# A change to a kernel

A Trainium2 kernel in raw Bass. Each change is traced through the code before it is run; then its result is given, and at the end why.

## The inputs

From the reference program:

~~~python
D_MODEL = 1024
BATCH = 1
SEQ = 256
DEPTH = 2
MEM_LEN = 256
HEAD_DIM = 64
SELF_WIDTH = 3 * D_MODEL // 4
N_MOBA_HEADS = SELF_WIDTH // HEAD_DIM
N_DIFF_HEADS = SELF_WIDTH // (2 * HEAD_DIM)
N_MEM_HEADS = 4
MEM_WIDTH = N_MEM_HEADS * HEAD_DIM
A_IN = 3 * SELF_WIDTH + MEM_WIDTH
B_IN = SELF_WIDTH + MEM_WIDTH
D_FF = 4 * D_MODEL
MOBA_BLOCK = 256
MOBA_TOPK = 3
Q_BLOCK = 128
MOBA_Q_CHUNK = 32
ROPE_THETA = 10000.0
EPS = 1e-6
NEG = -1e30
N_A_LAYERS = DEPTH // 2
N_B_LAYERS = DEPTH - N_A_LAYERS
DEPTH_2 = 1
CHUNK = 64
MIX_WIDTH = D_MODEL
A_WIDTH = MIX_WIDTH // 2
B_WIDTH = MIX_WIDTH - A_WIDTH
A_HEADS = A_WIDTH // HEAD_DIM
B_HEADS = B_WIDTH // HEAD_DIM
KV_LATENT = 128
IDX_HEADS = 4
IDX_DIM = 32
TOPK_MAX = 256
NUM_BUCKETS = 32
MAX_DISTANCE = 128
ROPE_BASE = 10000.0
RMS_EPS = 1e-6
GN_EPS = 1e-5
FFN_HIDDEN = ((-(-(8 * D_MODEL) // 3) + 255) // 256) * 256
IN_WIDTH = sum(IN_SIZES)
IN_OFFSETS = [int(o) for o in np.cumsum(IN_SIZES)[:-1]]
def setup_inputs(seed=0):
    out = dict(first_inputs(seed))
    for name, value in second_inputs(seed + 1).items():
        if name != "x":
            out[name + "_2"] = value
    return out
def setup_inputs(seed=0):
    import zlib
    import numpy as np
    out = dict(_drawn_inputs(seed))
    spreads = {}
    factors = {'a_lambda': 3.282,
     'a_mem_norm': 8.0,
     'kv_norm': 4.868,
     'b_norm_attn': 8.0,
     'b_mem_norm': 8.0,
     'q_norm_w_2': 8.0,
     'k_norm_w_2': 8.0,
     'kv_norm_w_2': 6.984,
     'rel_bias_2': 5.981,
     'ret_gn_w_2': 7.887,
     'ret_gn_b_2': 6.938,
     'norm2_w_2': 4.229}
    for name, (base, spread) in spreads.items():
        noise = np.random.default_rng([zlib.crc32(name.encode()), seed]).standard_normal(out[name].shape)
        drawn = base * np.exp(spread * noise) if base else spread * noise
        out[name] = __import__('jax').numpy.asarray(drawn.astype(out[name].dtype))
    for name, factor in factors.items():
        out[name] = (out[name] * factor).astype(out[name].dtype)
    return out
~~~

## The kernel

This version passes the check below. Parts that the changes do not touch are left out, as marked.

~~~python
from contextlib import ExitStack
import math
import numpy as np
import concourse.bass as bass
from concourse import mybir
F32 = mybir.dt.float32
F32R = mybir.dt.float32r
BF16 = mybir.dt.bfloat16
ACT = mybir.ActivationFunctionType
ALU = mybir.AluOpType
AX_X = mybir.AxisListType.X
P = 128
TOK = 256
NT = TOK // P
D = 1024
KT = D // P
DH = 64
COLS = 512
UK = 4
RING = 4
FRING = 3
AHEAD = 3
SELF = 768
# ... lines 24 to 36 left out
Q_QB, Q_KA, Q_IK, Q_C = 16, 20, 21, 22
# ... lines 38 to 42 left out
SMALL = 292
GAINS = ["a_mem_norm", "b_mem_norm", "a_norm_attn", "a_norm_mlp", "kv_norm", "b_norm_attn",
# ... lines 45 to 69 left out
def build(nc, A, out):
    UNITS = []
    def unit(w, rows, cols, nk=UK):
# ... lines 73 to 78 left out
        else:
            at, parts = 0, []
# ... lines 81 to 87 left out
    def chunk_units(w, cols):
        return [unit(w, h * UK * P, cols) for h in range(2)]
    STEPS = []
    count = Step()
    count.t, count.hi, count.chunk, count.s, count.o, count.item, count.resid = 0, 0, 0, 0, 0, 0, 0
    count.rstd, count.rope, count.exp, count.relu2, count.osq, count.ss = 0, 0, 0, 0, 0, 0
    count.decayed, count.w, count.dots = 0, 0, 0
    free = {}
    def add(kind):
        st = Step()
        st.kind = kind
        STEPS.append(st)
        return st
    ctx = ExitStack()
    with ctx:
# ... lines 103 to 106 left out
        raw = sb("raw", [P, RING, UK * COLS])
        whi = sb("whi", [P, RING, UK * COLS], F32R)
        wlo = sb("wlo", [P, RING, UK * COLS], F32R)
        x = sb("x", [P, NT, D])
        set_hi = [sb(f"set{i}_hi", [P, KT, TOK], F32R) for i in range(2)]
        set_lo = [sb(f"set{i}_lo", [P, KT, TOK], F32R) for i in range(2)]
        o_nat = sb("o_nat", [P, NT, D])
        zq = sb("zq", [P, 2, NT, COLS])
        rt = sb("rope_tmp", [P, 2, COLS])
        qk = sb("qk", [P, 24, TOK])
        v = sb("v", [P, NT, SELF])
        e = sb("e", [P, 2, COLS])
        wT = sb("wT", [P, 2, COLS])
        memkv = sb("memkv", [P, 2, COLS])
        rope1 = sb("rope1_sb", [P, NT, 4 * 32])
        rope2 = sb("rope2_sb", [P, NT, 4 * 32])
# ... lines 123 to 130 left out
        qkn = sb("qkn", [P, 2, DH])
        wukv = sb("wukv", [P, 2, DH])
        dec = sb("dec", [P, NT, 16])
        selmask = sb("selmask", [P, NT, TOK], BF16)
        stat = sb("stat", [P, STATS])
        newton = sb("newton", [P, 2, 16])
        minus_half = sb("minus_half", [P, 16])
        junk1 = sb("junk1", [P, P], BF16)
        rel8 = sb("rel8", [32, 8])
        mem_nat = o_nat
        hidden = zq[:, 0, :, :]
        zs = o_nat[:, 0, 0:2 * SMALL].rearrange("p (t n) -> p t n", t=2)
        sn = o_nat[:, 1, 0:768].rearrange("p (t b n) -> p t b n", t=2, b=3)
        relu_dots = wT[:, :, :].rearrange("p a b -> p (a b)").rearrange("p (h n) -> p h n", h=4)
        score = [o_nat[:, 0, 840:968], o_nat[:, 0, 584:840]]
        work = o_nat[:, 1, 768:1024]
        btoep = [memkv[:, :, :].rearrange("p a b -> p (a b)").rearrange("p (h n) -> p h n", h=4),
                 set_lo[1][:, 0:4, :].bitcast(F32)]
        fgb = qk[:, 16:20, :].rearrange("p a b -> p (a b)")
        gn = zq[:, 0, :, :]
        junk = wT[:, :, :].rearrange("p a b -> p (a b)").bitcast(BF16).rearrange("p (t n) -> p t n", t=NT)
        lamrow = rt[:, 0, 0:256].rearrange("p (a b d) -> p a b d", a=2, b=2)
        lamprod = rt[:, 0, 256:384].rearrange("p (a d) -> p a d", a=2)
        onehot = e[0:32, 0, :]
        biasvec = e[0:8, 1, :]
        grow = [qk[0:len(group) * KT, 23 - i, 0:P] for i, group in enumerate((GAINS[:FIRST], GAINS[FIRST:]))]
        headq = qk[:, 0:16, :].rearrange("p (b c) n -> p b c n", c=2)
        ncol = [0]
        def col(n):
            ncol[0] += n
            assert ncol[0] <= STATS, ncol
            return stat[:, ncol[0] - n:ncol[0]]
        pb = lambda n: ctx.enter_context(nc.psum_tensor(n, [P, COLS], F32))
        Pb = [pb(f"proj{i}") for i in range(2)]
        Tb = [pb(f"turn{i}") for i in range(2)]
        Sb = [pb(f"score{i}") for i in range(2)]
# ... lines 167 to 177 left out
        chunk_evac = sem("chunk_evac")
# ... lines 179 to 194 left out
        sel_done = sem("sel_done")
        kava_done = sem("kava_done")
# ... lines 197 to 204 left out
        ob_done = sem("ob_done")
        sum_done = sem("sum_done")
# ... lines 207 to 228 left out
        def turn_operand(src, half, gains, ready, set_free, cols=None):
            st = add("turn_operand")
            st.src, st.half, st.gains, st.ready, st.set_free = src, half, gains, ready, set_free
            st.use, st.hi = [t_use(), t_use()], count.hi
            count.hi += 2
            return st.use
        split_next = [0]
        def split(u):
            while split_next[0] <= u:
                st = add("split")
                st.u = split_next[0]
                split_next[0] += 1
        def multiply(u, lhs, k0, use, bank, start, stop, hold=False, tiles=range(NT)):
            st = add("multiply")
            st.u, st.lhs, st.k0, st.use, st.bank, st.start = u, lhs, k0, use, bank, start
            st.stop, st.freed, st.tiles = stop, [free[bank, t] for t in range(NT)] if start else None, tiles
            if not hold:
                split(u + AHEAD)
        def multiply_around(action, *a):
            multiply(*a, hold=True, tiles=[0])
            done = action()
            multiply(*a, hold=True, tiles=[1])
            return done
        def half_around(action, us, h, lhs, use, bank="P"):
            done = multiply_around(action, us[h], lhs, UK * h, use, bank, h == 0, h == 1)
            split(us[h] + AHEAD)
            return done
        def evacuate(u, pieces, scale, slot_free=None, silu=False, bank="P"):
            st = add("evacuate")
            st.u, st.pieces, st.scale, st.chunk = u, pieces, scale, count.chunk
            st.slot_free, st.silu, st.bank = slot_free, silu, bank
            for t in range(NT):
                free[bank, t] = (chunk_evac, 2 * count.chunk + t + 1)
            count.chunk += 1
            return st
        def rope(slot, n, table):
            st = add("rope")
            st.slot, st.n, st.table, st.chunk, st.rope = slot, n, table, count.chunk, count.rope
            count.rope += 1
            return st
        def turn_heads(src, blocks, pieces, ready):
            st = add("turn_heads")
            st.src, st.blocks, st.pieces, st.ready = src, blocks, pieces, ready
            st.use = [t_use(), t_use()]
            return st.use
        LOW, HIGH, ALL = slice(0, DH), slice(DH, P), slice(0, P)
        tok = lambda t: slice(t * P, (t + 1) * P)
        def pairs(a, first, n):
            return [(ALL, slice(a, a + n), lambda t: qk[:, first:first + n, tok(t)])]
# ... lines 278 to 310 left out
        def mix(it):
            count.w += 1
            it.w = count.w
            st = add("mix")
            st.it = it
        def turn_weights(it):
            it.use = t_use()
            st = add("turn_weights")
            st.it = it
        def attend(it, vneed):
            it.o, it.o_free = o_use()
            it.vneed = vneed
            if it.kind == "diff":
                count.osq += 1
                it.osq = count.osq
            st = add("attend")
            st.it = it
            return it.o + 1
# ... lines 329 to 349 left out
        g_at = lambda name: GAINS.index(name) * KT
        zfree = [None, None]
# ... lines 352 to 360 left out
        def out_units(w, rows=(0, 512)):
            return [unit(w, r, [(c, COLS)]) for r in rows for c in (0, COLS)]
        def mul_chunk_half(us, h, lhs, uses, bank="P", mixed=()):
            multiply(us[h], lhs, UK * h, uses[h], bank, h == 0, h == 1, hold=True)
            for it in mixed:
                mix(it)
            split(us[h] + AHEAD)
# ... lines 368 to 384 left out
        def rope_ready(r):
            return lambda t: (rope_done, 2 * r + t + 1)
        ev = evacuate(memA[1], mem_pieces(0), rs_mem)
# ... lines 388 to 396 left out
        zfree[0] = mkA + 1
# ... lines 398 to 403 left out
        ev = evacuate(vm[1], [((0, 256), lambda t: v[:, t, 512:768]), ((256, 512), lambda t: zq[:, 0, t, 0:256])],
                      rs_x, slot_free=zfree[0])
# ... lines 406 to 410 left out
        zfree[1] = h_use[0] + 1
        multiply(v0[0], 0, 0, x1[0], "P", True, False, hold=True, tiles=[0])
        d = [diff_item(0, 0), diff_item(0, 1)]
        qm_use = turn_heads(zq[:, 0], [0, 1], heads(0, 6, 2), chunk_ready(ev.chunk))[-1]
        zfree[0] = qm_use + 1
        multiply(v0[0], 0, 0, x1[0], "P", True, False, hold=True, tiles=[1])
# ... lines 417 to 420 left out
        mul_chunk_half(v0, 1, 0, x1, mixed=(d[2], d[3]))
        ev = evacuate(v0[1], [((0, 512), lambda t: v[:, t, 0:512])], rs_x)
# ... lines 423 to 427 left out
        mul_chunk_half(qk1, 1, 0, x1, mixed=m[0:2])
# ... lines 429 to 433 left out
        mul_chunk_half(qk2, 0, 0, x1, mixed=m[2:4])
# ... lines 435 to 439 left out
        zfree[1] = h_use[1] + 1
# ... lines 441 to 444 left out
            multiply(memB[h], 1, UK * h, mB[h], "P", h == 0, h == 1, hold=True, tiles=[t])
# ... lines 446 to 448 left out
        zfree[0] = h_use[2] + 1
# ... lines 450 to 465 left out
        ev = evacuate(memB[1], mem_pieces(1), rs_mem, slot_free=zfree[1])
        memB_chunk = ev.chunk
        def finish_attention(w, items, o_half, last_qset_unit, oset, gain, vneed, around):
            ua, ub, uc, ud = out_units(w)
            o1 = turn_operand(o_nat, 0, [(None, oset, 0)], (o_evac, o_half), 2 * last_qset_unit + 2)[-1]
# ... lines 471 to 483 left out
            o2 = multiply_around(lambda: turn_operand(o_nat, 1, [(None, oset, UK)], (o_evac, o_all), 0)[-1],
                                 ub, oset, 0, o1, "S", True, False)
            return out_tail(ub, (uc, oset, UK, o2), (ud, oset, UK, o2), 1 - oset, gain), done
        def out_tail(u, third, fourth, xset, gain):
            multiply(*third, "P", False, True, hold=True)
            r = residual(0, "P", third[0], None)
            split(u + AHEAD)
            a = multiply_around(lambda: turn_operand(x, 0, [(gain, xset, 0)], (resid_done, r.r + 2), 0)[-1],
                                *fourth, "S", False, True)
            r = residual(1, "S", fourth[0], None)
            split(third[0] + AHEAD)
            return a, r
        def memory_keys():
            return turn_heads(zq[:, 1], [0, 1], mem_keys, chunk_ready(memB_chunk))[-1]
        (uses_a, r), mkB = finish_attention(A["a_w_out"][0], d[8:12], o8, qk2[1], 0, g_at("a_norm_mlp"), vneed,
                                            memory_keys)
        zfree[1] = mkB + 1
# ... lines 501 to 542 left out
        a0, r1, last = mlp_end(base, g_at("b_norm_attn"), sc)
# ... lines 544 to 552 left out
        xb = [a0, a1]
# ... lines 554 to 563 left out
        zfree[1] = qm_use + 1
        m = [mem_item(0, 0, qm_use, mkB), mem_item(0, 1, qm_use, mkB)]
        mul_chunk_half(k0, 1, 0, xk, mixed=(m[0], m[1]))
# ... lines 567 to 571 left out
        zfree[0] = q_use + 1
        memV = (chunk_evac, 2 * memB_chunk + 2)
        mul_chunk_half(kv1, 0, 0, xk, mixed=(m[2], m[3]))
        attend(m[0], memV); attend(m[1], memV); turn_weights(m[2]); turn_weights(m[3])
        k_use = turn_heads(zq[:, 1], [0, 1, 2, 3], pairs(0, 16, 4), rope_ready(r2_.rope))[-1]
        zfree[1] = k_use + 1
        attend(m[2], memV); attend(m[3], memV)
# ... lines 579 to 581 left out
        mul_chunk_half(kv1, 1, 0, xk, mixed=(c[0], c[1]))
        ev = evacuate(kv1[1], [((0, 256), lambda t: zq[:, 0, t, 0:256]), ((256, 512), lambda t: v[:, t, 0:256])],
                      rs_b, slot_free=zfree[0])
        v_first = (chunk_evac, 2 * ev.chunk + 2)
        r3_ = rope(0, 256, rope1)
        turn_weights(c[0]); turn_weights(c[1])
        c += [causal_item(1, 0), causal_item(1, 1)]
        mul_chunk_half(v1, 0, 0, xk, mixed=(c[2], c[3]))
        k2_use = turn_heads(zq[:, 0], [0, 1], pairs(0, 20, 2), rope_ready(r3_.rope))[-1]
        zfree[0] = k2_use + 1
        attend(c[0], v_first); attend(c[1], v_first); turn_weights(c[2]); turn_weights(c[3])
        c += [causal_item(2, 0), causal_item(2, 1)]
        mul_chunk_half(v1, 1, 0, xk, mixed=(c[4], c[5]))
        ev = evacuate(v1[1], [((0, 512), lambda t: v[:, t, 256:768])], rs_b)
        v_all = (chunk_evac, 2 * ev.chunk + 2)
        attend(c[2], v_first); attend(c[3], v_first); turn_weights(c[4]); turn_weights(c[5])
        c += [causal_item(3, 0), causal_item(3, 1)]
        attend(c[4], v_all); attend(c[5], v_all)
        mix(c[6]); mix(c[7]); turn_weights(c[6]); turn_weights(c[7])
        c += [causal_item(4, 0), causal_item(4, 1)]
        attend(c[6], v_all); o8 = attend(c[7], v_all)
        mix(c[8]); mix(c[9]); turn_weights(c[8]); turn_weights(c[9])
        c += [causal_item(5, 0), causal_item(5, 1)]
        mix(c[10]); mix(c[11])
        (uses_a, r), _ = finish_attention(A["b_w_out"][0], c[8:12], o8, q0[1], 1, g_at("b_norm_mlp"), v_all,
                                          lambda: None)
        st = add("late_loads")
        st.o, st.e = count.o, ITEMS[-1].exp + 1
        sc, base = mlp(A["b_w_up"][0], A["b_w_down"][0], 0, uses_a, r, g_at("b_norm_mlp"))
        a0, r1, last = mlp_end(base, g_at("norm1_w_2"), sc)
# ... lines 612 to 618 stand in the diff
        xb = [a0, a1]
# ... lines 620 to 641 stand in the diff
            st = add("index_scores")
            st.t, st.n, st.per, st.use, st.banks, st.dots = t, n, per, sn_use, [], count.dots
            st.m8, st.ind = col(8), col(4)
            for b in range(4 // per):
                count.dots += 1
                st.banks.append(s_use((dots_done, count.dots)))
            return st
        def retention_scores(p, after):
            st = add("retention_scores")
            st.p, st.use, st.banks, st.after = p, max(kb_use, qb_use), [], after
            for a in range(2):
                count.decayed += 1
                st.banks.append(s_use((decayed, count.decayed)))
        def retention_out(p):
            st = add("retention_out")
            st.p, st.need = p, vr_need
            st.o, st.o_free = o_use()
            return o_full, st.o + 1
        def idx_item(p, t):
            return scores("idx", p, t, p, qk[:, Q_KA, :], max(ka_use, qa_use))
        def select(ix, first, last):
            st = add("select")
            st.st, st.rounds = ix, (first, last)
        def step(kind, of):
# ... lines 666 to 753 stand in the diff
            n = 2 * FCHUNK
            parts = [(A[nm][0][h * UK * P:(h + 1) * UK * P, j * FCHUNK:(j + 1) * FCHUNK]
                      .rearrange("(k p) n -> p k n", p=P), slice(0, UK), slice(i * FCHUNK, (i + 1) * FCHUNK))
                     for i, nm in enumerate(("w_gate_2", "w_up_2"))]
            un = Step()
            un.n, un.nk, un.parts = n, UK, parts
            UNITS.append(un)
            return len(UNITS) - 1
        def unit_fdown(j):
            return unit(A["w_down_2"][0], j * FCHUNK, [(0, D)], nk=2)
# ... lines 764 to 768 left out
        use1 = multiply_around(lambda: turn_operand(x, 1, [(g_at("norm2_w_2"), 0, UK)], (resid_done, r.r + 2), 0)[-1],
                               fbase, 0, 0, uses_a, "O", True, False)
        split(fbase + AHEAD)
        rs_f = statistics(x, (resid_done, r.r + 2))
        multiply(fbase + 1, 0, UK, use1, "O", False, True)
        for t in range(NT):
            free["O", t] = (relu2_done, count.relu2 + t + 1)
        st = add("ffn")
        st.base, st.uset, st.hset, st.t0, st.hi0 = fbase, 1, 0, count.t, count.hi
        st.relu0, st.rs = count.relu2, rs_f
        st.freed = {b: [free[b, t] for t in range(NT)] for b in "PSO"}
        st = add("store")
        st.u, st.rs, st.r = len(UNITS) - 1, rs_f, count.resid
# ... lines 782 to 798 left out
        def _(sp):
# ... lines 800 to 837 left out
            def load_gains(group):
                names = (GAINS[:FIRST], GAINS[FIRST:])[group]
                for i, g in enumerate(names):
                    g_ap = A[g] if len(A[g].shape) == 1 else A[g][0]
                    sp.dma_start(grow[group][i * KT:(i + 1) * KT, :], g_ap.rearrange("(k p) -> k p", p=P))\
                      .then_inc(gains_landed[group], 16)
            def load_constants():
# ... lines 845 to 853 left out
                for dst, name in ((rope1, "rope1"), (rope2, "rope2"), (dec, "decays")):
                    sp.dma_start(dst[:], A[name].rearrange("(t p) n -> p t n", p=P)).then_inc(consts_landed, 16)
                sp.dma_start(onehot, A["bucket_onehot"]).then_inc(consts_landed, 16)
                sp.dma_start(rel8[:], A["rel_bias_2"]).then_inc(consts_landed, 16)
                sp.dma_start(wukv[:, 0, :], A["w_uk_2"][0]).then_inc(consts_landed, 16)
                sp.dma_start(wukv[:, 1, :], A["w_uv_2"][0]).then_inc(consts_landed, 16)
# ... lines 860 to 867 left out
            while u < N_UNITS:
                if u == 1:
                    load_memory(1)
                if u == 2:
                    sp.dma_start(x[:], A["x"][0].rearrange("(t p) n -> p t n", p=P)).then_inc(x_landed, 16)
# ... lines 873 to 883 left out
            last = STEPS[-1]
            for i, (half, t) in enumerate((c, t) for c in range(2) for t in range(NT)):
                sp.wait_ge(resid_done, last.r + i + 1)
# ... lines 887 to 890 left out
        def _(pool):
# ... lines 892 to 906 left out
            def inverse_of_sums(dst, ss, n, eps=EPS):
                sums[0] += 1
                pool.wait_ge(sum_done, sums[0])
                inverse_rms(dst, ss, n, eps).then_inc(inverse_done, 1)
            def do_rope(st):
                nh = st.n // DH
                for t in range(NT):
                    pool.wait_ge(chunk_evac, 2 * (st.chunk - 1) + t + 1)
                    if st.rope or t:
                        pool.wait_ge(rope_done, 2 * st.rope + t)
# ... lines 917 to 922 left out
                    for i in range(2):
                        sin = st.table[:, t, 64 + 32 * i:96 + 32 * i].unsqueeze(1).broadcast_to([P, nh, DH // 2])
                        last = pool.tensor_tensor(t2[:, :, i, :], zh[:, :, 1 - i, :], sin, ALU.mult)
# ... lines 926 to 928 left out
            for st in STEPS:
# ... lines 930 to 952 left out
                elif st.kind == "rope":
                    do_rope(st)
                elif st.kind == "statistics":
                    pool.wait_ge(ss_done, st.sums + 1)
                    ins = inverse_rms(st.rs, st.ss, D)
                    if st.what == "square":
                        behind(ins)
                        ins = pool.tensor_tensor(st.rs, st.rs, st.rs, ALU.mult)
                    ins.then_inc(rstd_done, 1)
                    if st.what == "final":
                        pool.wait_ge(ss_done, st.sums + 2)
                        behind(inverse_rms(st.r2, st.ss2, D))
                        pool.tensor_tensor(st.rs, st.rs, st.r2, ALU.mult).then_inc(rstd_done, 1)
# ... lines 966 to 971 left out
                elif st.kind == "query_norm":
                    pool.wait_ge(*st.after)
                    for t in range(NT):
                        pool.wait_ge(chunk_evac, 2 * st.chunk + t + 1)
                        pool.tensor_tensor(rt[:, t, :], zq[:, 0, t, :], zq[:, 0, t, :], ALU.mult).then_inc(qsq_done, 1)
# ... lines 977 to 990 stand in the diff
                    pool.wait_ge(yn_done, 1)
                    pool.wait_ge(*st.st.gate)
                    pool.wait_ge(gn_landed, 32)
                    behind(pool.tensor_tensor(y, y, gn[:, 0, :], ALU.mult))
                    behind(pool.tensor_tensor(y, y, gn[:, 1, :], ALU.add))
                    pool.tensor_tensor(y, y, zq[:, 1, 0, :], ALU.mult).then_inc(ob_done, 1)
        @block.scalar
        def _(act):
# ... lines 999 to 1009 left out
            def mlp_chunk(st, j, peel, last=False):
                u0 = st.base + 2 + AHEAD + (4 * peel)
                one = (lambda u: split_hi(u)) if isinstance(j, int) else (lambda u: split_hi_loop(u, j, peel, 4))
                one(u0)
                hidden_hi(st, j, UK, 2)
# ... lines 1015 to 1017 left out
                if last:
                    hidden_hi(st, j + 1, 0, 2)
                one(u0 + 3)
            def relu(multiplied, bank=Pb):
                for t in range(NT):
                    act.wait_ge(mul_done, multiplied + (t + 1))
                    act.activation(hidden[:, t, :], bank[t][:], ACT.Relu).then_inc(relu_done, 1)
            def ffn_chunk(st, j, peel):
                u0 = st.base + 2 + AHEAD + 3 * peel
# ... lines 1027 to 1038 left out
            def silu(st, multiplied, bank=Pb):
# ... lines 1040 to 1046 left out
            for st in STEPS:
# ... lines 1048 to 1080 left out
                elif st.kind == "evacuate":
                    act.wait_ge(rstd_done, st.scale.n_done)
                    for t in range(NT):
                        act.wait_ge(mul_done, 2 * st.u + t + 1)
                        if st.slot_free and t == 0:
                            act.wait_ge(t_full, st.slot_free)
# ... lines 1087 to 1089 left out
                        ins.then_inc(chunk_evac, 1)
# ... lines 1091 to 1128 left out
                elif st.kind == "late_loads":
                    act.wait_ge(o_evac, st.o)
                    act.dma_start(fgb, A["final_norm"].partition_broadcast(P)).then_inc(late_landed, 16)
# ... lines 1132 to 1135 left out
                elif st.kind == "gain_load":
                    act.wait_ge(t_full, st.free)
                    for i, g in enumerate(("ret_gn_w_2", "ret_gn_b_2")):
                        act.dma_start(gn[:, i, :], A[g][0].partition_broadcast(P)).then_inc(gn_landed, 16)
# ... lines 1140 to 1148 left out
                elif st.kind == "shared_kv":
# ... lines 1150 to 1154 left out
                    ins.then_inc(kava_done, 1)
# ... lines 1156 to 1161 left out
                elif st.kind == "ffn":
                    act.wait_ge(rstd_done, st.rs.n_done)
# ... lines 1164 to 1170 left out
        def _(pe):
# ... lines 1172 to 1189 left out
            def turn_gains(group):
                n = (FIRST, len(GAINS) - FIRST)[group] * KT
                pe.wait_ge(gains_landed[group], 16 * (n // KT))
                if group:
                    pe.wait_ge(gain_cols, 1)
                pe.transpose(Sb[gain_s[group] % 2][:, 0:n], grow[group], ident[0:n, 0:n]).then_inc(s_full, 1)
            def turn_bank(n, src, tiles):
                for i, k in enumerate(tiles):
                    for t in range(NT):
                        at = (i * NT + t) * P
# ... lines 1200 to 1203 left out
            def mlp_chunk(st, j, peel, first, last=False):
                u0 = st.base + 2 + 4 * peel
                at = lambda base, per: j * per + (base - per * peel)
                for h in range(2):
                    u = u0 + h
                    pe.wait_ge(lo_done, at(u + 1, 4))
                    for t in range(NT):
                        if h == 0 and first:
                            wait(st.freed["P"][t])
                        elif h == 0:
                            pe.wait_ge(relu2_done, at(st.relu0 + 2 * peel + t + 1, 2))
# ... lines 1215 to 1218 left out
                for c, b in enumerate("SO"):
                    u = u0 + 2 + c
                    pe.wait_ge(lo_done, at(u + 1, 4))
# ... lines 1222 to 1257 left out
            def ffn_chunk(st, j, peel, first, between=None):
                u0 = st.base + 2 + 3 * peel
                at = lambda base, per: j * per + (base - per * peel)
                for h in range(2):
                    u = u0 + h
                    pe.wait_ge(lo_done, at(u + 1, 3))
                    for t in range(NT):
                        if h == 0 and first:
                            wait(st.freed["P"][t])
                        elif h == 0:
                            pe.wait_ge(relu2_done, at(st.relu0 + 2 * peel + t + 1, 2))
# ... lines 1269 to 1272 left out
                pe.wait_ge(lo_done, at(u0 + 3, 3))
                ffn_down(st, u0 + 2, 0, first, False, between)
            for st in STEPS:
# ... lines 1276 to 1307 left out
                elif st.kind == "scores":
# ... lines 1309 to 1311 left out
                    if it.kind == "idx":
                        pe.wait_ge(sel_done, it.t + 1)
                        pe.wait_ge(bias_landed, 32)
                    S = Sb[it.s % 2]
# ... lines 1316 to 1340 left out
                elif st.kind == "attend":
# ... lines 1342 to 1346 left out
                    O = Ob[it.o % 2]
# ... lines 1348 to 1417 left out
        def _(dve):
# ... lines 1419 to 1432 left out
            def relu2(st, j, bank=Pb):
                for t in range(NT):
                    dve.wait_ge(relu_done, j * 2 + (st.relu0 + t + 1))
                    dve.tensor_tensor(hidden[:, t, :], hidden[:, t, :], bank[t][:], ALU.mult).then_inc(relu2_done, 1)
# ... lines 1437 to 1470 left out
            for st in STEPS:
# ... lines 1472 to 1525 left out
                elif st.kind == "scores":
                    it = st.it
                    dve.wait_ge(s_full, it.s + 1)
                    S = Sb[it.s % 2][:, 0:2 * it.n].rearrange("p (c n) -> p c n", c=2)
# ... lines 1530 to 1544 left out
                elif st.kind == "attend":
                    it = st.it
                    O = Ob[it.o % 2][:, 0:P]
                    at = it.pair * P + (SELF if it.kind == "mem" else 0)
# ... lines 1549 to 1560 left out
                elif st.kind == "residual":
                    if st.scale is not None:
                        dve.wait_ge(rstd_done, st.scale.n_done)
                    for t in range(NT):
                        dve.wait_ge(mul_done, 2 * st.u + t + 1)
                        xs = x[:, t, st.half * COLS:(st.half + 1) * COLS]
                        if st.scale is None:
                            ins = dve.tensor_tensor(xs, xs, bank_of[st.bank][t][:], ALU.add)
                        else:
                            ins = dve.scalar_tensor_tensor(out=xs, in0=bank_of[st.bank][t][:],
                                                           scalar=st.scale.rs[:, t:t + 1], in1=xs,
                                                           op0=ALU.mult, op1=ALU.add)
                        ins.then_inc(resid_done, 1)
                elif st.kind == "mlp":
# ... lines 1575 to 1578 left out
                    mlp_chunk(st, CHUNKS - 2, CHUNKS - 2, last=True)
                elif st.kind == "query_norm":
                    for t in range(NT):
                        dve.wait_ge(qsq_done, t + 1)
                        ins = dve.tensor_reduce(st.ss[:, 8 * t:8 * t + 8], heads_view(rt[:, t, :]), AX_X, ALU.add)
                    ins.then_inc(sum_done, 1)
                elif st.kind == "query_scale":
                    wait_inverse()
                    for t in range(NT):
                        z = heads_view(zq[:, 0, t, :])
                        dve.tensor_tensor(z, z, spread(st.st.rs[:, 8 * t:8 * t + 8], DH), ALU.mult).then_inc(qn_done, 1)
                elif st.kind == "small_norm":
                    for t in range(NT):
                        dve.wait_ge(chunk_evac, 2 * st.chunk + t + 1)
                        c = zs[:, t, 0:P]
                        ins = dve.tensor_tensor_reduce(sn[:, t, 2, :], c, c, 1.0, 0.0, ALU.mult, ALU.add,
                                                       st.ss[:, t:t + 1])
                    ins.then_inc(sum_done, 1)
                    for t in range(NT):
                        z = zs[:, t, :]
                        dve.tensor_copy(sn[:, t, 0, :], z[:, P:2 * P])
                        dve.tensor_copy(sn[:, t, 1, :].rearrange("p (r d) -> p r d", r=4),
                                        z[:, 2 * P:2 * P + 32].unsqueeze(1).broadcast_to([P, 4, 32]))
                    wait_inverse()
# ... lines 1603 to 1616 stand in the diff
                            ins = dve.scalar_tensor_tensor(out=sn[:, t, 0, c * DH:(c + 1) * DH], in0=sn[:, t, 1, 0:DH],
                                                           scalar=kv.rs[:, t:t + 1], in1=qkn[:, 0, :],
                                                           op0=ALU.mult, op1=ALU.mult)
                        ins.then_inc(ka_done, 1)
                elif st.kind == "index_sum":
                    ix = st.st
                    t, n = ix.t, ix.n
                    behind(dve.tensor_scalar(ix.ind, zs[:, t, 2 * P + 32:SMALL], IDX_W_SCALE, None, ALU.mult))
                    dve.wait_ge(dots_done, ix.dots + len(ix.banks))
                    sc = score[t]
# ... lines 1627 to 1634 left out
                    behind(dve.memset(sc[0:DH, n - DH:n], BELOW))
                elif st.kind == "select":
                    ix = st.st
                    t, n = ix.t, ix.n
                    bufs = [score[t], work[:, 0:n]]
# ... lines 1640 to 1642 left out
                    if st.rounds[1] == TOPK // MAX8:
                        dve.tensor_scalar(selmask[:, t, 0:n], bufs[0], TAKEN, NEG, ALU.not_equal, ALU.mult)\
                           .then_inc(sel_done, 1)
                elif st.kind == "retention_scores":
                    for a, (s, _) in enumerate(st.banks):
                        dve.wait_ge(s_full, s + 1)
                        n = TOK - a * P
                        dve.wait_ge(*st.after)
# ... lines 1651 to 1654 left out
                            ins = dve.scalar_tensor_tensor(out=dst[:, 0:P], in0=src[:, 0:P],
                                                           scalar=dec[:, a, 8 + h:9 + h], in1=tri[:], op0=ALU.mult,
                                                           op1=ALU.mult)
                            if n > P:
                                ins = dve.tensor_scalar(dst[:, P:n], src[:, P:n], dec[:, a, 8 + h:9 + h], None,
                                                        ALU.mult)
                        ins.then_inc(decayed, 1)
                elif st.kind == "retention_out":
                    dve.wait_ge(o_full, st.o + 1)
                    dve.wait_ge(sel_done, 2)
                    for t in range(NT):
                        at = 512 + st.p * P
                        ins = dve.tensor_tensor(heads_view(o_nat[:, t, at:at + P], 2),
                                                heads_view(Ob[st.o % 2][:, tok(t)], 2),
                                                spread(dec[:, t, 2 * st.p:2 * st.p + 2], DH), ALU.mult)
                    ins.then_inc(o_evac, 1)
                elif st.kind == "group_center":
                    dve.wait_ge(o_evac, st.o)
                    for t in range(NT):
                        y, mu = heads_view(o_nat[:, t, 512:1024]), st.mu[:, 8 * t:8 * t + 8]
# ... lines 1675 to 1686 stand in the diff
                        dve.tensor_tensor(y, y, spread(group.rs[:, 8 * t:8 * t + 8], DH), ALU.mult).then_inc(yn_done, 1)
                elif st.kind == "group_gate":
                    y = o_nat[:, 1, 512:1024]
                    dve.wait_ge(yn_done, 2)
                    dve.wait_ge(*st.st.gate)
                    dve.wait_ge(gn_landed, 32)
                    behind(dve.tensor_tensor(y, y, gn[:, 0, :], ALU.mult))
                    behind(dve.tensor_tensor(y, y, gn[:, 1, :], ALU.add))
                    dve.tensor_tensor(y, y, zq[:, 1, 1, :], ALU.mult).then_inc(ob_done, 1)
# ... lines 1696 to 1702 left out
                elif st.kind == "store":
                    dve.wait_ge(rstd_done, st.rs.n_done)
                    for i, (c, t) in enumerate((c, t) for c in range(2) for t in range(NT)):
                        dve.wait_ge(mul_done, 2 * st.u + i + 1)
                        xs = x[:, t, c * COLS:(c + 1) * COLS]
                        dve.scalar_tensor_tensor(out=xs, in0=bank_of["SO"[c]][t][:], scalar=st.rs.rs[:, t:t + 1],
                                                 in1=xs, op0=ALU.mult, op1=ALU.add).then_inc(resid_done, 1)
def kernel(**inputs):
# ... lines 1711 to 1718 left out
    out = nc.dram_tensor("out_0", (1, TOK, D), F32, kind="ExternalOutput").ap()
    build(nc, aps, out)
    return run_bass_kernel_spmd(nc, [arrays], core_ids=[0]).results[0]["out_0"]
~~~

## The check

Each version is built for the chip and then run in the instruction-level simulator with its race detector on. The run must end, and the outputs must be finite and agree with the reference within bounds. A version can fail by a data race, a semaphore race, a deadlock, NaN or inf, wrong values, a read of memory that it has not written, or a refusal by the build. The simulator fills memory that was never written with NaN and refuses most reads of bytes that still belong to an earlier tile. The race detector takes semaphore waits and drains, with what follows from them, as order. Queue order serves between TensorE's matmuls and transposes, except in the row-tile case below; on another engine it does not order a compute instruction's write after an earlier compute instruction's read, whatever the distance. It also counts as data races, when nothing orders them, two engines on one PSUM bank and 32-partition quadrant, reads included; two matmuls from different row tiles of one tiling mode into one bank and quadrant; and two Pool instructions in which different Q7 cores both read or both write the same 16 partitions, the cores being counted from each operand's start partition. A wait on an engine's compute instruction covers its earlier compute instructions. Most reads of SBUF or PSUM bytes last written under another tensor's name are refused, padding included.

## Change 1, to the kernel above

~~~diff
--- before.py
+++ after.py
@@ -612,7 +612,7 @@
         w = A["w_in_2"][0]
         sm = [unit(w, h * UK * P, [(512, SMALL)]) for h in range(2)]
         at = 512 + SMALL
-        kb, qa, qb, vb, gb = (chunk_units(w, [(c, COLS)]) for c in (at + COLS, 0, at, at + 2 * COLS, at + 3 * COLS))
+        kb, qb, vb, qa, gb = (chunk_units(w, [(c, COLS)]) for c in (at + COLS, at, at + 2 * COLS, 0, at + 3 * COLS))
         a1 = multiply_around(lambda: turn_operand(x, 1, [(g_at("norm1_w_2"), 0, UK)], (resid_done, r1.r + 2), 0)[-1],
                              sm[0], 0, 0, a0, "P", True, False)
         split(sm[0] + AHEAD)
@@ -620,22 +620,23 @@
         add("bias_load").u = last
         rs_2 = statistics(x, (resid_done, r1.r + 2), kind="final", factor=a1 + 1)
         mul_chunk_half(sm, 1, 0, xb)
-        mul_chunk_half(kb, 0, 0, xb, "O")
+        mul_chunk_half(kb, 0, 0, xb, "S")
         ev = evacuate(sm[1], [((0, SMALL), lambda t: zs[:, t, :])], rs_2)
         small = add("small_norm")
         small.chunk, small.ss, small.rs = ev.chunk, col(2), col(2)
-        mul_chunk_half(kb, 1, 0, xb, "O")
-        evacuate(kb[1], [((0, 512), lambda t: zq[:, 1, t, :])], rs_2, slot_free=zfree[1], bank="O")
+        mul_chunk_half(kb, 1, 0, xb, "S")
+        evacuate(kb[1], [((0, 512), lambda t: zq[:, 1, t, :])], rs_2, slot_free=zfree[1], bank="S")
         rk = rope(1, 512, rope2)
-        mul_chunk_half(qa, 0, 0, xb, "S")
+        mul_chunk_half(qb, 0, 0, xb, "O")
         INDEX_BLOCK = [8, 10, 9, 11]
         index_q = lambda h: (lambda t: qk[32 * h:32 * h + 32, INDEX_BLOCK[h]:INDEX_BLOCK[h] + 1, tok(t)])
         def turn_small():
             return turn_heads(sn[:, :, :, :].rearrange("p t b n -> p t (b n)"), [0, 1, 2],
                               [(slice(32 * h, 32 * h + 32), slice(0, 1), index_q(h)) for h in range(4)] +
                               pairs(1, Q_IK, 2), lambda t: (sn_done, t + 1))[-1]
-        sn_use = half_around(turn_small, qa, 1, 0, xb[1], "S")
-        ev = evacuate(qa[1], [((0, 512), lambda t: zq[:, 0, t, :])], rs_2, slot_free=zfree[0], bank="S")
+        sn_use = half_around(turn_small, qb, 1, 0, xb[1], "O")
+        evacuate(qb[1], [((0, 512), lambda t: zq[:, 0, t, :])], rs_2, slot_free=zfree[0], bank="O")
+        rq = rope(0, 512, rope2)
         def index_scores(t):
             n = P * (t + 1)
             per = COLS // n
@@ -666,88 +667,91 @@
             add(kind).st = of
         def tile(us, h, t, use):
             multiply(us[h], 0, UK * h, use[h], "P", h == 0, h == 1, hold=True, tiles=[t])
-        tile(qb, 0, 0, xb)
+        tile(vb, 0, 0, xb)
         i0 = index_scores(0)
         kava = add("shared_kv")
         kava.use, kava.s, kava.ss, kava.rs = sn_use, s_use((kava_done, 1)), col(2), col(2)
         va_need = (kava_done, 1)
         step("index_sum", i0)
-        step("shared_key_norm", kava)
-        qn = add("query_norm")
-        qn.chunk, qn.ss, qn.rs, qn.after = ev.chunk, col(16), col(16), rope_ready(rk.rope)(1)
-        tile(qb, 0, 1, xb)
-        split(qb[0] + AHEAD)
+        step("shared_key_sum", kava)
+        tile(vb, 0, 1, xb)
+        split(vb[0] + AHEAD)
         i1 = index_scores(1)
         kb_use = turn_heads(zq[:, 1], [0, 1, 2, 3], heads(0, 4, 4), rope_ready(rk.rope))[-1]
         zfree[1] = kb_use + 1
         step("index_sum", i1)
-        step("query_scale", qn)
-        tile(qb, 1, 0, xb)
+        tile(vb, 1, 0, xb)
         select(i0, 0, 4)
-        tile(qb, 1, 1, xb)
-        split(qb[1] + AHEAD)
-        evacuate(qb[1], [((0, 512), lambda t: zq[:, 1, t, :])], rs_2, slot_free=zfree[1])
-        rq = rope(1, 512, rope2)
+        step("shared_key_norm", kava)
+        tile(vb, 1, 1, xb)
+        split(vb[1] + AHEAD)
+        ev = evacuate(vb[1], [((0, 512), lambda t: v[:, t, 0:512])], rs_2)
+        vr_need = (chunk_evac, 2 * ev.chunk + 2)
+        qb_use = turn_heads(zq[:, 0], [0, 1, 2, 3], pairs(0, Q_QB, 4), rope_ready(rq.rope))[-1]
+        zfree[0] = qb_use + 1
+        retention_scores(0, rope_ready(rq.rope)(1))
+        tile(qa, 0, 0, xb)
+        r = retention_out(0)
+        retention_scores(1, r)
         select(i0, 4, 8)
+        tile(qa, 0, 1, xb)
+        split(qa[0] + AHEAD)
+        r = retention_out(1)
+        retention_scores(2, r)
         ka_use = turn_heads(sn[:, :, 0, :].rearrange("p t n -> p t n"), [0], pairs(0, Q_KA, 1),
                             lambda t: (ka_done, t + 1))[-1]
+        tile(qa, 1, 0, xb)
+        r = retention_out(2)
+        retention_scores(3, r)
+        select(i1, 0, 8)
+        tile(qa, 1, 1, xb)
+        split(qa[1] + AHEAD)
+        ev = evacuate(qa[1], [((0, 512), lambda t: zq[:, 0, t, :])], rs_2, slot_free=zfree[0])
+        qn = add("query_norm")
+        qn.chunk, qn.ss, qn.rs = ev.chunk, col(16), col(16)
+        qn.after = retention_out(3)
+        step("query_scale", qn)
+        group = add("group_center")
+        group.o, group.mu, group.va, group.rs = qn.after[1], col(16), col(16), col(16)
+        tile(gb, 0, 0, xb)
+        step("group_sum", group)
+        tile(gb, 0, 1, xb)
+        split(gb[0] + AHEAD)
+        tile(gb, 1, 0, xb)
         qa_use = turn_heads(zq[:, 0], [0, 1, 2, 3], heads(0, 0, 4), lambda t: (qn_done, t + 1))[-1]
         zfree[0] = qa_use + 1
         st = add("gain_load")
         st.free = zfree[0]
-        tile(vb, 0, 0, xb)
-        select(i1, 0, 4)
+        step("group_scale", group)
+        tile(gb, 1, 1, xb)
         d = [idx_item(0, 0), idx_item(1, 0)]
-        tile(vb, 0, 1, xb)
         mix(d[0]); mix(d[1])
-        split(vb[0] + AHEAD)
-        select(i1, 4, 8)
+        split(gb[1] + AHEAD)
+        evacuate(gb[1], [((0, 512), lambda t: zq[:, 1, t, :])], rs_2, slot_free=zfree[1], silu=True)
+        group.gate = (chunk_evac, 2 * count.chunk)
         turn_weights(d[0]); turn_weights(d[1])
+        d += [idx_item(2, 0), idx_item(3, 0)]
+        step("group_gate", group)
+        attend(d[0], va_need); attend(d[1], va_need)
+        mix(d[2]); mix(d[3])
+        ua, ub, uc, ud = out_units(A["w_out_2"][0], (512, 0))
+        o2 = turn_operand(o_nat, 1, [(None, 1, UK)], (ob_done, 2), 0)[-1]
+        turn_weights(d[2]); turn_weights(d[3])
         d += [idx_item(0, 1), idx_item(1, 1)]
-        attend(d[0], va_need); attend(d[1], va_need)
-        tile(vb, 1, 0, xb)
-        mix(d[2]); mix(d[3]); turn_weights(d[2]); turn_weights(d[3])
-        d += [idx_item(2, 0), idx_item(2, 1)]
         attend(d[2], va_need); attend(d[3], va_need)
-        tile(vb, 1, 1, xb)
-        mix(d[4]); mix(d[5])
-        split(vb[1] + AHEAD)
-        ev = evacuate(vb[1], [((0, 512), lambda t: v[:, t, 0:512])], rs_2)
-        vr_need = (chunk_evac, 2 * ev.chunk + 2)
-        turn_weights(d[4]); turn_weights(d[5])
-        d += [idx_item(3, 0), idx_item(3, 1)]
+        multiply(ua, 1, UK, o2, "P", True, False, hold=True, tiles=[0])
+        mix(d[4]); mix(d[5]); turn_weights(d[4]); turn_weights(d[5])
+        d += [idx_item(2, 1), idx_item(3, 1)]
         attend(d[4], va_need); attend(d[5], va_need)
-        qb_use = turn_heads(zq[:, 1], [0, 1, 2, 3], pairs(0, Q_QB, 4), rope_ready(rq.rope))[-1]
-        zfree[1] = qb_use + 1
-        tile(gb, 0, 0, xb)
+        multiply(ua, 1, UK, o2, "P", True, False, hold=True, tiles=[1])
         mix(d[6]); mix(d[7]); turn_weights(d[6]); turn_weights(d[7])
-        retention_scores(0, rope_ready(rq.rope)(1))
+        split(ua + AHEAD)
+        multiply(ub, 1, UK, o2, "S", True, False, hold=True, tiles=[0])
         attend(d[6], va_need)
         o_a = attend(d[7], va_need)
-        tile(gb, 0, 1, xb)
-        split(gb[0] + AHEAD)
-        r = retention_out(0)
-        retention_scores(1, r)
         o1 = turn_operand(o_nat, 0, [(None, 1, 0)], (o_evac, o_a), 0)[-1]
-        tile(gb, 1, 0, xb)
-        r = retention_out(1)
-        retention_scores(2, r)
-        tile(gb, 1, 1, xb)
-        split(gb[1] + AHEAD)
-        evacuate(gb[1], [((0, 512), lambda t: zq[:, 1, t, :])], rs_2, slot_free=zfree[1], silu=True)
-        r = retention_out(2)
-        retention_scores(3, r)
-        ua, ub, uc, ud = out_units(A["w_out_2"][0])
-        last = multiply_around(lambda: retention_out(3), ua, 1, 0, o1, "P", True, False)
-        group = add("group_center")
-        group.o, group.mu, group.va, group.rs = last[1], col(16), col(16), col(16)
-        group.gate = (chunk_evac, 2 * count.chunk)
-        step("group_scale", group)
-        split(ua + AHEAD)
-        step("group_gate", group)
-        o2 = multiply_around(lambda: turn_operand(o_nat, 1, [(None, 1, UK)], (ob_done, 2), 0)[-1],
-                             ub, 1, 0, o1, "S", True, False)
-        uses_a, r = out_tail(ub, (uc, 1, UK, o2), (ud, 1, UK, o2), 0, g_at("norm2_w_2"))
+        multiply(ub, 1, UK, o2, "S", True, False, hold=True, tiles=[1])
+        uses_a, r = out_tail(ub, (uc, 1, 0, o1), (ud, 1, 0, o1), 0, g_at("norm2_w_2"))
         fbase = len(UNITS)
         gate_up = lambda j: [unit_gate(j, h) for h in range(2)]
         def unit_gate(j, h):
@@ -977,14 +981,14 @@
                     inverse_of_sums(st.rs, st.ss, DH)
                 elif st.kind == "small_norm":
                     inverse_of_sums(st.rs, st.ss, P)
-                elif st.kind == "shared_key_norm":
+                elif st.kind == "shared_key_sum":
                     inverse_of_sums(st.st.rs, st.st.ss, DH)
                 elif st.kind == "group_center":
                     for t in range(NT):
                         pool.wait_ge(yc_done, t + 1)
                         y = o_nat[:, t, 512:1024]
                         pool.tensor_tensor(rt[:, t, :], y, y, ALU.mult).then_inc(ysq_done, 1)
-                elif st.kind == "group_scale":
+                elif st.kind == "group_sum":
                     inverse_of_sums(st.st.rs, st.st.va, DH, GN_EPS)
                 elif st.kind == "group_gate":
                     y = o_nat[:, 0, 512:1024]
@@ -1603,14 +1607,15 @@
                     for t in range(NT):
                         dve.scalar_tensor_tensor(out=sn[:, t, 2, :], in0=zs[:, t, 0:P], scalar=st.rs[:, t:t + 1],
                                                  in1=kvn[:], op0=ALU.mult, op1=ALU.mult).then_inc(sn_done, 1)
+                elif st.kind == "shared_key_sum":
+                    dve.wait_ge(kava_done, 1)
+                    for t in range(NT):
+                        ka = sn[:, t, 1, 0:DH]
+                        ins = dve.tensor_tensor_reduce(sn[:, t, 2, 0:DH], ka, ka, 1.0, 0.0, ALU.mult, ALU.add,
+                                                       st.st.ss[:, t:t + 1])
+                    ins.then_inc(sum_done, 1)
                 elif st.kind == "shared_key_norm":
                     kv = st.st
-                    dve.wait_ge(kava_done, 1)
-                    for t in range(NT):
-                        ka = sn[:, t, 1, 0:DH]
-                        ins = dve.tensor_tensor_reduce(sn[:, t, 2, 0:DH], ka, ka, 1.0, 0.0, ALU.mult, ALU.add,
-                                                       kv.ss[:, t:t + 1])
-                    ins.then_inc(sum_done, 1)
                     wait_inverse()
                     for t in range(NT):
                         for c in range(2):
@@ -1675,12 +1680,14 @@
                         behind(dve.tensor_reduce(mu, y, AX_X, ALU.add))
                         behind(dve.tensor_scalar(mu, mu, 1.0 / DH, None, ALU.mult))
                         dve.tensor_tensor(y, y, spread(mu, DH), ALU.subtract).then_inc(yc_done, 1)
-                elif st.kind == "group_scale":
+                elif st.kind == "group_sum":
                     group = st.st
                     for t in range(NT):
                         dve.wait_ge(ysq_done, t + 1)
                         ins = dve.tensor_reduce(group.va[:, 8 * t:8 * t + 8], heads_view(rt[:, t, :]), AX_X, ALU.add)
                     ins.then_inc(sum_done, 1)
+                elif st.kind == "group_scale":
+                    group = st.st
                     wait_inverse()
                     for t in range(NT):
                         y = heads_view(o_nat[:, t, 512:1024])
~~~

### Trace

1. Hunks in order.
 - Hunk 1: chunk order becomes kb, qb, vb, qa, gb; the column offsets stay paired with their names (kb at+512, qb at, vb at+1024, qa 0, gb at+1536).
 - Hunk 2: kb moves to bank group S. qb takes O and evacuates to zq slot 0, followed by `rq = rope(0, 512, rope2)`. qa no longer sits here.
 - Hunk 3: the schedule is rewritten. vb precedes qa, and retention runs between the two halves of `select(i0)` and before `select(i1)`. query_norm follows `retention_out(3)`, and group_center is split from the sum. The index attention comes later, and w_out_2 takes rows 512 first. Touches Sb, Ob, o_nat, zq, rt, sn, qk, v, sel_done, o_full, decayed, sum_done, inverse_done.
 - Hunk 4: Pool renames: shared_key_sum and group_sum own the `inverse_of_sums` calls.
 - Hunks 5 and 6: DVE splits shared_key_norm and group_scale into a sum step and a scale step.

2. Unit order. Units are loaded in the order in which `unit` is called. The new list is kb, qb, vb, qa, gb, and consumption runs kb, qb, vb, qa, gb. `split(u + AHEAD)` follows each pair of tiles in that order. At the tail, `out_units(A["w_out_2"][0], (512, 0))` gives ua and ub for rows 512.. and uc and ud for rows 0... They multiply lhs offset UK with o2 first and then offset 0 with o1, so rows and lhs blocks match. This closes.

3. Banks of kb and qb. Does S have a recorded free before kb? `st.freed = [free[bank, t] ...] if start` is taken at the first half, and qa already started on S after the same `mlp_end`. kb's evacuation with `bank="S"` then sets free["S", t] before index_scores(0) asks for score banks. How s_use consults that is in lines left out. qb on O stands where kb stood. Nothing printed contradicts either use.

4. zq slot 0. qb is evacuated with `slot_free=zfree[0]`, roped, then turned, and `zfree[0] = qb_use + 1`. qa is then evacuated into slot 0 with that value. The evacuation waits `t_full` at zfree[0], which follows the transposes that read slot 0. gb goes to slot 1 with zfree[1] = kb_use + 1. The gain_load into gn (slot 0) waits `qa_use + 1`. The slot chain is whole.

5. Sum and inverse pairing. DVE's sum_done order is small_norm, shared_key_sum, query_norm, group_sum. Pool's `inverse_of_sums` calls come in the step order small_norm, shared_key_sum, query_norm, group_sum. DVE's `wait_inverse()` calls come as small_norm, shared_key_norm, query_scale, group_scale. All three orders agree, so the split itself pairs correctly. Between shared_key_sum and shared_key_norm, DVE runs index_sum(i1) and select(i0,0,4), neither of which needs the inverse. This closes.

6. rt. Pool's query_norm writes rt after `st.after`, now (o_full, o+1) of retention_out(3), where it was a rope_done value before. On Pool, rt was last used by rq's rope, and retention_scores(0) waits on `rope_ready(rq.rope)(1)` in a chain that leads to that o_full. In group_center, Pool writes rt behind yc_done, which DVE raises after its own query_norm reduce. That order is semaphore based.

7. The wait inside retention_out. What does DVE need before it writes o_nat columns 512..? The printed lines are:
 `dve.wait_ge(o_full, st.o + 1)`
 `dve.wait_ge(sel_done, 2)`
and the write is `o_nat[:, t, at:at + P]` with at = 512 + 128p. For p=0 this is columns 512:640 in both t. In t=0 those columns overlap zs (0:584) and score[1] (584:840), so the wait protects live data. The diff has no hunk on these lines, so the wait remains.

8. Who raises sel_done? The printed increment is in DVE's select: `if st.rounds[1] == TOPK // MAX8:` and then the tensor_scalar to selmask `.then_inc(sel_done, 1)`. The reader `pe.wait_ge(sel_done, it.t + 1)` confirms a count of one per token tile: 1 after i0 and 2 after i1. In the old schedule i0 used rounds (0,4),(4,8) and i1 used (0,4),(4,8). The new one uses (0,4),(4,8) and (0,8). The final round is 8, so a select with rounds (0,4) does not increment, and one with (0,8) does.

9. Walk DVE's `for st in STEPS` in the new order, with sel_done at 0 on entry.
 - index_sum(i0): no change.
 - shared_key_sum: no change.
 - index_sum(i1): no change.
 - select(i0, 0, 4): sel_done stays 0.
 - shared_key_norm: raises ka_done.
 - retention_scores(0): waits s_full and `rope_ready(rq.rope)(1)`, then raises decayed twice.
 - retention_out(0): waits o_full, then sel_done >= 2. The value is 0.
 - retention_scores(1), then select(i0, 4, 8): would raise sel_done to 1.
 - retention_out(1), retention_scores(2), retention_out(2), retention_scores(3), then select(i1, 0, 8): would raise it to 2.
Both increments stand behind the wait in the same engine's stream.

10. Could the wait be passed some other way? Suppose the (0,4) round did count: the value would be 1 at retention_out(0), still short of 2. Does another engine raise sel_done? In the printed code the name occurs at its creation, in PE's wait, in retention_out's wait and in select's increment. Might DVE run select ahead of a waiting instruction? The Trainium skill's TensorE page calls the ACT and DVE queues strict FIFO and gives reordering to PE alone. The VectorE stream therefore stops at this wait. In the old order both halves of `select(i1)` stood before `retention_out(0)`, so the value was 2 by then.

11. What the stop does to others. PE can issue the product of retention_out(0) and reach the scores for retention_scores(1), but further decayed values never arrive. No scores of the index attention can start, because their `pe.wait_ge(sel_done, 1)` would never be met either. ACT and Pool run out of ready chunks, the residuals are never added, and the store waits on resid_done for ever.

12. Would a race be met earlier? Before retention_out(0), the new accesses include kb in S, qb in O, vb in P and the v write at `v[:, t, 0:512]`. v's last readers are the causal items, whose outputs fed the earlier out projection and the whole MLP through semaphores, so the write comes after them. qk blocks 16:20 take qb (Q_QB = 16). fgb aliases those blocks, and late_loads lands there before the final statistics. Its reader's lines are left out, but this chunk already used rs_2, whose factor depends on that step, and qb's evacuation waits on `st.scale.n_done`. The bank chains of step 3 hold as printed. No unordered pair appears before the stop.

13. Forecast. Ranked first is the certain circular wait: VectorE waits for sel_done to reach 2 in retention_out(0), while both increments of sel_done lie later in VectorE's own stream. It holds on every schedule. The left-out s_use details are only a small possibility of an earlier race. The version should hang.

Verdict before the run: it deadlocks (chance of passing: 2 in 100).

### Result

The version deadlocked.

~~~text
DeadlockException: Deadlock detected!
simulate(): machine quiescent with 9 timeline(s) still parked — deadlock:
  Core 0: DVE waits for an instruction of its own.
  The program has branches, so an instruction said to be still to come may never run.
  Core 0: DVE is stuck at I-7025 (TensorTensor, kernel.py:1672): sel_done (Sem128) is 0 and must be >= 2. DVE I-7053 (TensorScalarPtr, kernel.py:1649) would add 1, but comes 18 instructions after this wait, on the same engine; 1 more instruction would add to it.
  Core 0: SP is stuck at I-429 (DMACopy, kernel.py:810): lo_done (Sem105) is 107 and must be >= 108. DVE I-7055 (TensorTensor, kernel.py:1432) would add 1, but comes 19 instructions after I-7025, where DVE is stuck; 16 more instructions would add to it.
  Core 0: ACT is stuck at I-1896 (Activation, kernel.py:1101): t_full (Sem107) is 130 and must be >= 131. PE I-5304 (Matmult, kernel.py:1309) would add 1, but comes 13 instructions after I-5287, where PE is stuck; 27 more instructions would add to it.
  Core 0: PE is stuck at I-5287 (EventSemaphore, just before kernel.py:1410): decayed (Sem134) is 2 and must be >= 4. DVE I-7032 (TensorScalarPtr, kernel.py:1664) would add 1, but comes 6 instructions after I-7025, where DVE is stuck; 5 more instructions would add to it.
  Core 0: PL is stuck at I-864 (EventSemaphore, just before kernel.py:
~~~

## Trying a fix

Steps 7 to 9 found it. DVE is stuck at I-7025 in `retention_out(0)`: `sel_done` is 0, must be 2, and I-7053 comes 18 instructions later. The wait guards `score[1]`, so both remaining selects must precede the write; the printed message is cut at PL.

~~~diff
--- before.py
+++ after.py
@@ -692,7 +692,8 @@
         retention_scores(0, rope_ready(rq.rope)(1))
         tile(qa, 0, 0, xb)
+        select(i0, 4, 8)
+        select(i1, 0, 8)
         r = retention_out(0)
         retention_scores(1, r)
-        select(i0, 4, 8)
         tile(qa, 0, 1, xb)
         split(qa[0] + AHEAD)
@@ -704,5 +705,4 @@
         r = retention_out(2)
         retention_scores(3, r)
-        select(i1, 0, 8)
         tile(qa, 1, 1, xb)
         split(qa[1] + AHEAD)
~~~

Both increments now precede the wait, and the selects need only the two index sums, already done. The scores are consumed before `o_nat` columns 512 onward are overwritten. Chunk order, banks and split sum steps stay as changed. The two selects now run back to back over `work`, and the later retention, norm and output schedule has never run; a race hidden there, in the left-out bank or buffer bookkeeping, is the main risk. Chance of passing: 75 in 100.

The patched version passed the check.

The pass confirms that the wait closes once both increments precede it, and the schedule hidden behind the stop showed no fault; the patched version was not run on a chip. It cures the fault, but both selects now stand between `retention_scores(0)` and `retention_out(0)` and no longer among the later retention steps. "The wait guards `score[1]`, so both remaining selects must precede the write" gives the wrong ground for `select(i0, 4, 8)`: `retention_out(0)` writes columns 512:640 and so touches neither `score[0]` (840:968) nor `work` (768:1024), and it is the wait's count of 2 that puts that select first. Moving the scores and `work` out of columns 512:1024 would be another way, with the wait then changed to match. "need only the two index sums" is false: `select(i0, 4, 8)` also needs `select(i0, 0, 4)`.

## Why change 1 failed

A wait can never be met when the increments that it needs come later in its own in-order stream. The code gives the count and the Trainium skill's TensorE page the strict FIFO of VectorE, so a chip would hang too. In the passing kernel both halves of both selects stood before `retention_out(0)`, which also kept retention's columns 512 to 1023 off live `score` and `work`.

The trace in hindsight. The forecast was right. Steps 7 to 10 decided it: step 7 kept the wait of 2, step 8 found the incrementing select, and step 9 placed both increments behind `retention_out(0)`. The forecast does not rest on the slips that follow. Step 1 says that retention runs before `select(i1)` and that query_norm follows `retention_out(3)`; `retention_out(3)` comes after `select(i1, 0, 8)`, and `add("query_norm")` stands before it, so only Pool's part waits for its product through `qn.after`. Step 1 also has group_center split from the sum, but group_center was already its own step and the sum was split from group_scale. Step 11 ends with a wait on `resid_done`, but the message has SP stopped earlier, at a DMA that needs `lo_done` 108. Step 8 inferred `TOPK // MAX8` as 8 from the round arguments, since the constant is left out; the printed 0 settles that (0, 4) does not count. Steps 3 and 12 rested partly on left-out bank lines; the patched version's pass, with the new schedule kept except for the place of two selects, settles those doubts for the simulator.

To carry over. When a reordering moves a step that waits on a semaphore raised by its own in-order engine, or a step that raises it, recount the increments that now precede the wait, and find which buffers the wait was guarding before judging its removal.
